# A change to a kernel

A Trainium2 kernel in Tile for eight cores. Each change is traced through the code before it is run; then its result is given, and at the end why.

## The inputs

From the reference program:

~~~python
D_MODEL = 1024
BATCH = 1
SEQ = 2048
DEPTH = 1
CHUNK = 64
N_META = 16
D_CONV = D_MODEL // 2
N_SB_HEADS = 8
SB_HEAD_DIM = 64
D_SB = N_SB_HEADS * SB_HEAD_DIM
D_MIX = D_CONV + D_SB
CONV_WIDTH = 31
Q_BLOCK = 128
D_IN_PROJ = 3 * D_CONV + 4 * D_SB
RMS_EPS = 1e-6
LN_EPS = 1e-5
kernel_name = "hymba_conformer_stickbreaking_trunk"
_drawn_inputs = setup_float32
def setup_float32(seed: int = 0) -> dict:
    key = jax.random.key(0)
    ks = jax.random.split(key, 12)
    f32 = jnp.float32
    nrm = lambda k, shape, s: jax.random.normal(k, shape, f32) * s
    return {
        "x": nrm(ks[0], (BATCH, SEQ, D_MODEL), 1.0),
        "meta_tokens": nrm(ks[1], (N_META, D_MODEL), 1.0),
        "pre_norm_g": 1.0 + nrm(ks[2], (DEPTH, D_MODEL), 0.02),
        "post_norm_g": 1.0 + nrm(ks[3], (DEPTH, D_MODEL), 0.02),
        "w_in": nrm(ks[4], (DEPTH, D_MODEL, D_IN_PROJ), D_MODEL ** -0.5),
        "conv_w": nrm(ks[5], (DEPTH, CONV_WIDTH, D_CONV), CONV_WIDTH ** -0.5),
        "conv_b": nrm(ks[6], (DEPTH, D_CONV), 0.02),
        "conv_ln_g": 1.0 + nrm(ks[7], (DEPTH, D_CONV), 0.02),
        "conv_ln_b": nrm(ks[8], (DEPTH, D_CONV), 0.02),
        "w_pw2": nrm(ks[9], (DEPTH, D_CONV, D_CONV), D_CONV ** -0.5),
        "b_pw2": nrm(ks[10], (DEPTH, D_CONV), 0.02),
        "w_out": nrm(ks[11], (DEPTH, D_MIX, D_MODEL), D_MIX ** -0.5),
    }
def setup_float32(seed=0):
    import zlib
    import numpy as np
    out = dict(_drawn_inputs(seed))
    spreads = {}
    factors = {'post_norm_g': 4.248,
     'conv_b': 3.023,
     'conv_ln_g': 4.783,
     'conv_ln_b': 5.923,
     'b_pw2': 3.341}
    for name, (base, spread) in spreads.items():
        noise = np.random.default_rng([zlib.crc32(name.encode()), seed]).standard_normal(out[name].shape)
        drawn = base * np.exp(spread * noise) if base else spread * noise
        out[name] = __import__('jax').numpy.asarray(drawn.astype(out[name].dtype))
    for name, factor in factors.items():
        out[name] = (out[name] * factor).astype(out[name].dtype)
    return out
def setup_inputs():
    return {k: jnp.asarray(v).astype(jnp.bfloat16) for k, v in setup_float32(0).items()}
~~~

## The kernel

This version passes the check below. Lines that stand in the diff are not repeated here, as marked.

~~~python
import ml_dtypes
import numpy as np
import concourse.bass as bass
from concourse import mybir
DT = mybir.dt
ALU = mybir.AluOpType
AF = mybir.ActivationFunctionType
BF = DT.bfloat16
F32 = DT.float32
GROUPS = [list(range(8))]
NB = 16
A_BLKS = 8
B_BLKS = 7
KPAD = 128
def input_shard_spec():
    return {}
def _bf(a):
    return np.asarray(a, dtype=np.float32).astype(ml_dtypes.bfloat16)
def _consts():
    ident = np.eye(128, dtype=np.float32)
    q = np.arange(128)[:, None]
    k = np.arange(128)[None, :]
    neg = np.where(k < q, 0.0, -30000.0).astype(np.float32)
    m32 = (np.arange(128)[:, None] % 32 == np.arange(32)[None, :]).astype(np.float32)
    ones = np.full((128, 128), 1.0 / 512.0, np.float32)
    cst = np.concatenate([ident, neg, m32, ones], axis=1)
    sel = np.zeros((8, 76, 76), np.float32)
    for r in range(8):
        sel[r] = np.eye(76)
        if r == 0:
            sel[r, 0:30, 0:30] = 0
            for j in range(16):
                sel[r, 60 + j, 14 + j] = 1.0
    return _bf(cst), _bf(sel.reshape(8 * 76, 76))
def kernel(tc, ins, outs):
    nc = tc.nc
    out = outs[0]
    out2 = out[0]
    x = ins["x"][0]
    w_in = ins["w_in"][0]
    cst_np, sel_np = _consts()
    cst_d = nc.inline_tensor(cst_np, name="cst_tab")
    sel_d = nc.inline_tensor(sel_np, name="sel_tab")
    pid = nc.sync.partition_id()
    pidp = nc.gpsimd.partition_id()
    from contextlib import ExitStack
    es = ExitStack()
# ... lines 48 to 56 stand in the diff
    def after(d, first):
        tc.add_manual_dep(d.ins, first.ins.name, mybir.DependencyInfo(mybir.DependencyClass.Sync, mybir.DependencyReason.DATA), reason="dma order")
    warm = t1([1, 8], F32, "warm")
    nc.vector.memset(warm[:], 0.0)
    nc.scalar.activation(out=warm[:], in_=warm[:], func=AF.Sigmoid)
    xo = t1([128, 2, 1024], BF, "xo")
    hm = t1([76, 1024], BF, "hm", "T3")
    xv = x.rearrange("(b r p) d -> p r b d", b=2, r=8, p=128)
    nc.sync.dma_start(out=xo[:, 0, :], in_=xv[:, bass.ds(pid, 1), 0, :].rearrange("p r d -> p (r d)"))
    nc.sync.dma_start(out=xo[:, 1, :], in_=xv[:, bass.ds(pid, 1), 1, :].rearrange("p r d -> p (r d)"))
    nc.sync.dma_start(out=hm[0:30, :], in_=x[bass.ds((pid * 128 + 2018) % 2048, 30), :])
    nc.sync.dma_start(out=hm[30:60, :], in_=x[bass.ds(pid * 128 + 994, 30), :])
    cst = t1([128, 416], BF, "cst")
    nc.scalar.dma_start(out=cst[:], in_=cst_d[:, :])
    ident = cst[:, 0:128]
    negm = cst[:, 128:256]
    m32 = cst[:, 256:288]
    ones = cst[:, 288:416]
    vrow = t1([24, 128], BF, "vrow")
    nc.scalar.dma_start(out=vrow[0:8, :], in_=ins["pre_norm_g"][0].rearrange("(a p) -> a p", p=128))
    nc.scalar.dma_start(out=hm[60:76, :], in_=ins["meta_tokens"][:, :])
    sel = t1([76, 76], BF, "sel")
    nc.sync.dma_start(out=sel[:], in_=sel_d[bass.ds(pid * 76, 76), :])
    for j, nm in enumerate(("conv_b", "conv_ln_g", "conv_ln_b", "b_pw2")):
        nc.gpsimd.dma_start(out=vrow[8 + 4 * j:12 + 4 * j, :], in_=ins[nm][0].rearrange("(a p) -> a p", p=128))
    wnat = t1([31, 512], BF, "wnat")
    nc.gpsimd.dma_start(out=wnat[:], in_=ins["conv_w"][0])
    wglu = t1([128, 8, 1536], BF, "wglu", "G")
    wv_ = w_in.rearrange("(k p) n -> p k n", p=128)
    wqkvg = t1([128, 8, 256], BF, "wqkvg")
    for j in range(4):
        nc.sync.dma_start(out=wqkvg[:, :, 64 * j:64 * j + 64], in_=wv_[:, :, bass.ds(pid * 64 + 1536 + 512 * j, 64)])
    nc.sync.dma_start(out=wglu[:, :, 512:1024], in_=wv_[:, :, 512:1024])
    wpw2 = t1([128, 4, 512], BF, "wpw2")
    pgb = t1([128, 1024], BF, "pgb")
    xr = t1([128, 2, 1024], BF, "xr")
    def late_loads(first):
        after(nc.sync.dma_start(out=wglu[:, :, 1024:1536], in_=wv_[:, :, 1024:1536]), first)
        after(nc.sync.dma_start(out=wpw2[:], in_=ins["w_pw2"][0].rearrange("(k p) n -> p k n", p=128)), first)
        after(nc.sync.dma_start(out=pgb[:], in_=ins["post_norm_g"][0:1, :].to_broadcast([128, 1024])), first)
        for b in range(B_BLKS):
# ... lines 98 to 108 stand in the diff
    rs = t1([128, 3], F32, "rs")
# ... lines 110 to 127 stand in the diff
        for b in range(2):
            pt = PT.tile([128, 8, 128], BF, name="pt", tag="pt")
            for k in range(8):
                nc.tensor.transpose(pt[:, k, :], un[:, b, 128 * k:128 * k + 128], ident)
            lo, hi = (0, 8) if b == 0 else (0, 4)
            nc.vector.tensor_tensor(out=uT[:, b, lo:hi, :], in0=pt[:, lo:hi, :], in1=g8[:, lo:hi].unsqueeze(2).to_broadcast([128, hi - lo, 128]), op=ALU.mult)
            for k in range(hi, 8):
                uT_done = nc.scalar.activation(out=uT[:, b, k, :], in_=pt[:, k, :], func=AF.Copy, scale=g8[:, k:k + 1])
            inc = cc.remote_dma_broadcast_einops(uall[b][:], uT[:, b, :, :].rearrange("p k t -> p (k t)"), remote_sem=cc.sems[b], repeat="R p f -> S p R f")
        for b in range(2):
# ... lines 138 to 159 stand in the diff
            nc.tensor.matmul(pg[:, :, 30:158], w, uT[:, :, k, :], start=False, stop=(k == 7), skip_group_check=True)
        return pg
    def glu_b():
        for cb in range(4):
            pg = glu_mm(512, cb)
            nc.scalar.activation(out=sgb[:, cb, :, :], in_=pg[:], func=AF.Sigmoid)
    def glu_a():
        for cb in range(4):
            pg = glu_mm(0, cb)
            last = nc.vector.tensor_tensor(out=xs[:, cb, :, 0:158], in0=pg[:], in1=sgb[:, cb, :, :], op=ALU.mult)
            yield
# ... lines 171 to 186 stand in the diff
    for r in range(4):
        nc.vector.tensor_copy(wsel[32 * r:32 * r + 32, :, :], wps[32 * r:32 * r + 32, :, :].rearrange("p g (d f) -> p g d f", f=4)[:, :, :, r])
# ... lines 189 to 216 stand in the diff
            if i == 1:
                yield
        nc.scalar.copy(vv[:, 1 + 4 * j:5 + 4 * j, :], pv[:, :, 0:64])
        sg = W2.tile([128, 4, 64], F32, name="sg")
        nc.scalar.activation(out=sg[:], in_=pv[:, :, 64:128], func=AF.Sigmoid)
        nc.vector.tensor_tensor(out=gs[:, 4 * j:4 * j + 4, :], in0=pv[:, :, 64:128], in1=sg[:], op=ALU.mult)
        yield
    NA = 3
# ... lines 225 to 235 stand in the diff
    so_done = {}
    rA = t1([128, 4, 128], BF, "rA")
    rB = t1([128, 4, B_BLKS * 16], BF, "rB")
    rC = t1([128, 4, 128], BF, "rC")
    def chunks(i):
        n = i + 1
        res = []
        while n > 0:
            if n > 4:
                c = 4
            elif n == 4:
                c = 2
            else:
                c = n
# ... lines 250 to 310 stand in the diff
            inc = cc.remote_dma_broadcast_einops(dst, src, remote_sem=recv, rearrange=rearrange, repeat=repeat, sizes=sizes)
            cc.wait_inc(recv, inc, acquire=[dst])
    cT = t1([128, 2, 4, 128], BF, "cT")
    call = t1([128, 8, 512], BF, "call", "WD")
# ... lines 315 to 321 stand in the diff
                                     X[:, g, 320 * cb:320 * cb + 320].rearrange("p (s t) -> p s t", s=2)[:, :, 4 * d:4 * d + 128], start=(d == 0), stop=(d == 7),
                                     tile_position=(0, 32 * g), skip_group_check=True)
# ... lines 324 to 336 stand in the diff
            nc.vector.scalar_tensor_tensor(out=vj[:], in0=mu2[:, 1, 128 * sg_:128 * sg_ + 128], scalar=0.0, in1=ident, op0=ALU.max, op1=ALU.mult, accum_out=vd[:, sg_:sg_ + 1])
# ... lines 338 to 356 stand in the diff
            nc.scalar.activation(out=sl[:, cb, :], in_=yn2[:, cb, :], func=AF.Sigmoid, scale=lng[:, cb:cb + 1], bias=lnb[:, cb:cb + 1])
            nc.vector.tensor_scalar(out=lin[:, cb, :], in0=yn2[:, cb, :], scalar1=lng[:, cb:cb + 1], scalar2=lnb[:, cb:cb + 1], op0=ALU.mult, op1=ALU.add)
        cs = t1([128, 4, 256], BF, "cs")
# ... lines 360 to 366 stand in the diff
            yield
        exch(call[:], cT[:, 1, :, :].rearrange("p c t -> p (c t)"), "c", repeat="R p f -> S p R f")
        yield
# ... lines 370 to 376 stand in the diff
            nc.scalar.activation(out=sg[:], in_=pg[:], func=AF.Sigmoid)
            nc.vector.tensor_tensor(out=gate[:, cb, :, :], in0=pg[:], in1=sg[:], op=ALU.mult)
            yield
        nc.sync.dma_start(out=woc, in_=ins["w_out"][0, 0:512, :].rearrange("(k p) n -> p k n", p=128))
        wosv = ins["w_out"][0, 512:1024, :].rearrange("(h q l) n -> h l q n", h=8, q=4, l=16)
# ... lines 382 to 412 stand in the diff
    yBall_ = t1([128, B_BLKS, 1024], BF, "yBall_", "uall1")
    yAall = yAall_[:]
# ... lines 415 to 460 stand in the diff
~~~

## The check

Each version is built for the chip and then run in the instruction-level simulator with its race detector on. The run must end, and the outputs must be finite and agree with the reference within bounds. A version can fail by a data race, a semaphore race, a deadlock, NaN or inf, wrong values, a read of memory that it has not written, or a refusal by the build. The simulator fills memory that was never written with NaN and refuses most reads of bytes that still belong to an earlier tile. Tile gives a tile its slot at its first write; tiles of one tag take their slots in the order in which the code first writes them, while other ready work may be reordered; a deadlock over slots is found when the kernel is built.

## Change 1, to the kernel above

~~~diff
--- before.py
+++ after.py
@@ -48,9 +48,11 @@
     P1 = es.enter_context(tc.tile_pool(name="const", bufs=1))
     W3 = es.enter_context(tc.tile_pool(name="work", bufs=3))
     W2 = es.enter_context(tc.tile_pool(name="work2", bufs=2))
-    PZ = es.enter_context(tc.tile_pool(name="pz", bufs=4, space=bass.MemoryType.PSUM))
+    PZ = es.enter_context(tc.tile_pool(name="pz", bufs=2, space=bass.MemoryType.PSUM))
     PT = es.enter_context(tc.tile_pool(name="pt", bufs=2, space=bass.MemoryType.PSUM))
     PO = es.enter_context(tc.tile_pool(name="po", bufs=2, space=bass.MemoryType.PSUM))
+    ET = mybir.EngineType
+    es.enter_context(tc.manual_schedule(engines={ET.PE, ET.Activation, ET.DVE}))
     es.enter_context(nc.allow_non_contiguous_dma(reason="small strided loads"))
     def t1(shape, dt, name, tag=None):
         return P1.tile(shape, dt, name=name, tag=tag or name)
@@ -98,11 +100,11 @@
             after(nc.sync.dma_start(out=xr[16 * b:16 * b + 16, 0, :], in_=x[bass.ds(pid * 16 + 128 * (A_BLKS + b), 16), :]), first)
         after(nc.sync.dma_start(out=xr[:, 1, :], in_=x[128 * 15:2048, :]), first)
     vec = t1([128, 24], F32, "vec")
-    g8 = vec[:, 0:8]
+    g8 = t1([128, 8], F32, "g8")
     convb, lng, lnb, bpw = (vec[:, 8 + 4 * j:12 + 4 * j] for j in range(4))
-    vps = PZ.tile([128, 8], BF, name="vps", tag="z")
+    vps = PZ.tile([128, 8], BF, name="vps", tag="m")
     nc.tensor.transpose(vps[:, :], vrow[0:8, :], ident[0:8, 0:8])
-    nc.scalar.copy(g8, vps[:])
+    nc.scalar.activation(out=g8[:], in_=vps[:], func=AF.Copy, scale=32.0)
     mhalf = t1([128, 4], F32, "mhalf")
     nc.gpsimd.memset(mhalf[:], -0.5)
     ss = t1([128, 3], F32, "ss")
@@ -110,18 +112,20 @@
     un = t1([128, 2, 1024], BF, "un", "T1")
     junkh = t1([128, 1024], BF, "junkh", "T5")
     def rstd(c, m):
-        nc.vector.tensor_scalar(out=rs[0:m, c:c + 1], in0=ss[0:m, c:c + 1], scalar1=1.0 / 1024, scalar2=1e-6, op0=ALU.mult, op1=ALU.add)
-        nc.gpsimd.tensor_tensor(out=rs[0:m, c:c + 1], in0=rs[0:m, c:c + 1], in1=mhalf[0:m, 0:1], op=ALU.pow)
+        nc.vector.tensor_scalar(out=rs[0:m, c:c + 1], in0=ss[0:m, c:c + 1], scalar1=1024e-6, scalar2=None, op0=ALU.add)
+        return nc.gpsimd.tensor_tensor(out=rs[0:m, c:c + 1], in0=rs[0:m, c:c + 1], in1=mhalf[0:m, 0:1], op=ALU.pow)
+    uh = t1([76, 1024], BF, "uh", "T4")
     nc.scalar.activation(out=un[:, 0, :], in_=xo[:, 0, :], func=AF.Square, accum_out=ss[:, 0:1])
     rstd(0, 128)
     nc.vector.scalar_tensor_tensor(out=un[:, 1, :], in0=xo[:, 1, :], scalar=1.0, in1=xo[:, 1, :], op0=ALU.mult, op1=ALU.mult, accum_out=ss[:, 1:2])
     rstd(1, 128)
     nc.scalar.activation(out=junkh[0:76, :], in_=hm[:], func=AF.Square, accum_out=ss[0:76, 2:3])
-    rstd(2, 76)
-    for b in range(2):
-        nc.vector.tensor_scalar(out=un[:, b, :], in0=xo[:, b, :], scalar1=rs[:, b:b + 1], scalar2=None, op0=ALU.mult)
-    uh = t1([76, 1024], BF, "uh", "T4")
+    nc.vector.tensor_scalar(out=un[:, 0, :], in0=xo[:, 0, :], scalar1=rs[:, 0:1], scalar2=None, op0=ALU.mult)
+    rs_done = rstd(2, 76)
+    nc.vector.tensor_scalar(out=un[:, 1, :], in0=xo[:, 1, :], scalar1=rs[:, 1:2], scalar2=None, op0=ALU.mult)
     nc.vector.tensor_scalar(out=uh[:], in0=hm[:], scalar1=rs[0:76, 2:3], scalar2=None, op0=ALU.mult)
+    def late_pool(inst):
+        after(inst, rs_done)
     uT = t1([128, 2, 8, 128], BF, "uT")
     uall = [t1([128, 8, 1024], BF, f"uall{b}") for b in range(2)]
     with tc.collective(replica_groups=GROUPS, shared_outs=[uall[0][:], uall[1][:]], sems=2, stream="u") as cc:
@@ -138,22 +142,22 @@
             cc.wait_inc(cc.sems[b], inc, acquire=[uall[b][:]])
     after(nc.sync.dma_start(out=wglu[:, :, 0:512], in_=wv_[:, :, 0:512]), uT_done)
     uav = [uall[b][:].rearrange("p r (k t) -> p r k t", k=8) for b in range(2)]
-    ph = PZ.tile([128, 8, 60], F32, name="ph", tag="z")
-    pm = PZ.tile([128, 8, 16], F32, name="pm", tag="z")
+    ph = PZ.tile([128, 8, 60], F32, name="ph", tag="m")
+    pm = PZ.tile([128, 8, 16], F32, name="pm", tag="m")
     for k in range(8):
         nc.tensor.matmul(ph[:, k, :], uh[:, 128 * k:128 * k + 128], sel[:, 0:60], start=True, stop=True)
         nc.tensor.matmul(pm[:, k, :], uh[:, 128 * k:128 * k + 128], sel[:, 60:76], start=True, stop=True)
     uhT = t1([128, 8, 60], BF, "uhT")
-    nc.vector.tensor_tensor(out=uhT[:], in0=ph[:], in1=g8.unsqueeze(2).to_broadcast([128, 8, 60]), op=ALU.mult)
+    nc.vector.tensor_tensor(out=uhT[:], in0=ph[:], in1=g8[:].unsqueeze(2).to_broadcast([128, 8, 60]), op=ALU.mult)
     umT = t1([128, 8, 128], BF, "umT")
-    nc.gpsimd.memset(umT[:], 0.0)
-    nc.vector.tensor_tensor(out=umT[:, :, 112:128], in0=pm[:], in1=g8.unsqueeze(2).to_broadcast([128, 8, 16]), op=ALU.mult)
+    late_pool(nc.gpsimd.memset(umT[:], 0.0))
+    nc.vector.tensor_tensor(out=umT[:, :, 112:128], in0=pm[:], in1=g8[:].unsqueeze(2).to_broadcast([128, 8, 16]), op=ALU.mult)
     xs = t1([128, 4, 2, 160], BF, "xs")
-    nc.gpsimd.memset(xs[:, :, :, 158:160], 0.0)
+    late_pool(nc.gpsimd.memset(xs[:, :, :, 158:160], 0.0))
     sgb = t1([128, 4, 2, 158], BF, "sgb")
     X = t1([128, 4, 1280], BF, "X", "X")
     def glu_mm(half, cb):
-        pg = PZ.tile([128, 2, 158], F32, name="pg", tag="z")
+        pg = PZ.tile([128, 2, 158], F32, name="pg", tag="m")
         for k in range(8):
             w = wglu[:, k, half + 128 * cb: half + 128 * cb + 128]
             nc.tensor.matmul(pg[:, :, 0:30], w, uhT[:, k, :].rearrange("p (s t) -> p s t", s=2), start=(k == 0), stop=(k == 7), skip_group_check=True)
@@ -171,16 +175,14 @@
         xf = xs[:].rearrange("p c s t -> p (c s t)")
         for r in range(4):
             for g in range(4):
-                nc.sync.dma_start(out=X[32 * r:32 * r + 32, g, 0:1276], in_=xf[32 * g:32 * g + 32, r:r + 1276])
+                q = nc.sync if r < 2 else nc.scalar
+                q.dma_start(out=X[32 * r:32 * r + 32, g, 0:1276], in_=xf[32 * g:32 * g + 32, r:r + 1276])
         late_loads(last)
         yield
     glu_b()
-    vps2 = PZ.tile([128, 24], BF, name="vps2", tag="z")
-    nc.tensor.transpose(vps2[:, :], vrow[:], ident[0:24, 0:24])
-    nc.scalar.copy(vec[:, 8:24], vps2[:, 8:24])
     wrep = t1([31, 16, 4, 32], BF, "wrep", "T2")
-    nc.gpsimd.tensor_copy(wrep[:], wnat[:].rearrange("p (g c) -> p g c", c=32).unsqueeze(2).to_broadcast([31, 16, 4, 32]))
-    wps = PZ.tile([128, 16, 32], F32, name="wps", tag="z")
+    late_pool(nc.gpsimd.tensor_copy(wrep[:], wnat[:].rearrange("p (g c) -> p g c", c=32).unsqueeze(2).to_broadcast([31, 16, 4, 32])))
+    wps = PZ.tile([128, 16, 32], F32, name="wps", tag="m")
     for g in range(16):
         nc.tensor.matmul(wps[:, g, :], wrep[:, g, :, :].rearrange("p f c -> p (f c)"), ident[0:31, 0:32], start=True, stop=True)
     wsel = t1([128, 16, 8], BF, "wsel")
@@ -189,28 +191,33 @@
     WD = t1([128, 128, 32], BF, "WD", "WD")
     nc.gpsimd.tensor_tensor(out=WD[:], in0=wsel[:].rearrange("p g d -> p (g d)").unsqueeze(2).to_broadcast([128, 128, 32]),
                             in1=m32.unsqueeze(1).to_broadcast([128, 128, 32]), op=ALU.mult)
+    vps2 = PZ.tile([128, 24], BF, name="vps2", tag="m")
+    nc.tensor.transpose(vps2[:, :], vrow[:], ident[0:24, 0:24])
+    nc.scalar.copy(vec[:, 8:24], vps2[:, 8:24])
     qk = t1([128, 2048], BF, "qk")
     kT = t1([128, KPAD + 2048], BF, "kT")
     after(nc.gpsimd.memset(kT[64:128, :], 0.0), uT_done)
     vv = t1([128, 17, 64], BF, "vv")
     gs = t1([128, 16, 64], BF, "gs")
-    pkm = PZ.tile([128, 16], F32, name="pkm", tag="z")
+    pkm = PZ.tile([128, 16], F32, name="pkm", tag="m")
     for k in range(8):
         nc.tensor.matmul(pkm[0:64, :], wqkvg[:, k, 64:128], umT[:, k, 112:128], start=(k == 0), stop=(k == 7))
     nc.vector.tensor_copy(kT[0:64, 112:128], pkm[0:64, :])
-    pvm = PZ.tile([128, 64], F32, name="pvm", tag="z")
+    pvm = PZ.tile([128, 64], F32, name="pvm", tag="m")
     for k in range(8):
         nc.tensor.matmul(pvm[:], umT[:, k, :], wqkvg[:, k, 128:192], start=(k == 0), stop=(k == 7))
     nc.vector.tensor_copy(vv[:, 0, :], pvm[:])
     def proj(j):
         b, r0 = j // 2, 4 * (j % 2)
-        pq = PZ.tile([128, 512], F32, name="pq", tag="z")
+        pq = PZ.tile([128, 512], F32, name="pq", tag="m")
         for k in range(8):
             nc.tensor.matmul(pq[:], wqkvg[:, k, 0:128], uav[b][:, r0:r0 + 4, k, :], start=(k == 0), stop=(k == 7))
+            if k == 3:
+                yield
         nc.vector.tensor_copy(kT[0:64, KPAD + 512 * j:KPAD + 512 * j + 512], pq[64:128, :])
         nc.scalar.copy(qk[:, 512 * j:512 * j + 512], pq[:])
         yield
-        pv = PZ.tile([128, 4, 128], F32, name="pv", tag="z")
+        pv = PZ.tile([128, 4, 128], F32, name="pv", tag="m")
         for i in range(4):
             for k in range(8):
                 nc.tensor.matmul(pv[:, i, :], uav[b][:, r0 + i, k, :], wqkvg[:, k, 128:256], start=(k == 0), stop=(k == 7))
@@ -225,11 +232,11 @@
     abufs = []
     for i in range(NA):
         ab = t1([128, KPAD + 2048], BF, f"ab{i}")
-        nc.gpsimd.memset(ab[:, 0:112], 0.0)
+        late_pool(nc.gpsimd.memset(ab[:, 0:112], 0.0))
         abufs.append(ab)
     PB = [t1([128, 2072], F32, f"PB{i}") for i in range(2)]
     for pb_ in PB:
-        nc.gpsimd.memset(pb_[:, 2064:2065], 1.0)
+        late_pool(nc.gpsimd.memset(pb_[:, 2064:2065], 1.0))
     sA = t1([64, 8, 128], BF, "sA")
     sB = t1([64, 8, B_BLKS * 16], BF, "sB")
     sC = t1([16, 4, 128], BF, "sC")
@@ -250,61 +257,73 @@
             res.append(c)
             n -= c
         return res
-    def attn(i):
-        ab = abufs[i % NA]
-        o = PO.tile([128, 64], F32, name="o", tag="o")
+    class Chunk:
+        pass
+    seq = []
+    for i in range(NB):
         hi = KPAD + 128 * (i + 1)
-        Pb = PB[i % 2]
-        base = hi - 2064
-        top = True
         cl = chunks(i)
-        nmm = i + 2
         done = 0
         for ci, n in enumerate(cl):
-            last = ci == len(cl) - 1
-            lo_b = hi - 128 * n
-            lo = lo_b - 16 if last else lo_b
-            w = hi - lo
-            z = PZ.tile([128, 512], F32, name="z", tag="z")
-            nc.tensor.matmul(z[:, 0:w], qk[:, 128 * i:128 * i + 128], kT[:, lo:hi], start=True, stop=not top, skip_group_check=True)
-            if top:
-                nc.tensor.matmul(z[:, w - 128:w], ident, negm, start=False, stop=True, skip_group_check=True)
-            s = W3.tile([128, 512], F32, name="s")
-            nc.scalar.activation(out=s[:, 0:w], in_=z[:, 0:w], func=AF.Sigmoid, scale=-0.125)
-            a0, a1 = lo - base, hi - base
-            nc.vector.tensor_tensor_scan(out=Pb[:, a0:a1][:, ::-1], data0=s[:, 0:w][:, ::-1], data1=s[:, 0:w][:, ::-1],
-                                         initial=(1.0 if top else Pb[:, a1:a1 + 1]), op0=ALU.mult, op1=ALU.bypass)
-            nc.gpsimd.tensor_tensor(out=ab[:, lo:hi], in0=Pb[:, a0 + 1:a1 + 1], in1=Pb[:, a0:a1], op=ALU.subtract)
-            b0 = lo_b // 128 - (1 if last else 0)
-            nb = n + (1 if last else 0)
-            pt = PT.tile([128, 8, 128], BF, name="pt", tag="pt")
-            for j in range(nb):
-                nc.tensor.transpose(pt[:, j, :], ab[:, 128 * (b0 + j):128 * (b0 + j) + 128], ident)
-            aT = W3.tile([128, 5, 128], BF, name="aT")
-            nc.scalar.copy(aT[:, 0:nb, :], pt[:, 0:nb, :])
-            for j in range(nb):
-                nc.tensor.matmul(o[:], aT[:, j, :], vv[:, b0 + j, :], start=(done == 0), stop=(done == nmm - 1))
-                done += 1
-            hi = lo_b
-            top = False
-            if not last:
-                yield
-        sg = W2.tile([128, 64], BF, name="so")
-        so_done[i] = nc.vector.tensor_tensor(out=sg[:], in0=o[:], in1=gs[:, i, :], op=ALU.mult)
+            c = Chunk()
+            c.i, c.first, c.last, c.hi = i, ci == 0, ci == len(cl) - 1, hi
+            c.lo_b = hi - 128 * n
+            c.lo = c.lo_b - 16 if c.last else c.lo_b
+            c.w = c.hi - c.lo
+            c.base = KPAD + 128 * (i + 1) - 2064
+            c.b0 = c.lo_b // 128 - (1 if c.last else 0)
+            c.nb = n + (1 if c.last else 0)
+            c.j0, done = done, done + c.nb
+            seq.append(c)
+            hi = c.lo_b
+    oblk = {}
+    def st_z(c):
+        z = PZ.tile([128, 512], F32, name="z", tag="z")
+        nc.tensor.matmul(z[:, 0:c.w], qk[:, 128 * c.i:128 * c.i + 128], kT[:, c.lo:c.hi], start=True, stop=not c.first, skip_group_check=True)
+        if c.first:
+            nc.tensor.matmul(z[:, c.w - 128:c.w], ident, negm, start=False, stop=True, skip_group_check=True)
+        c.s = W3.tile([128, 512], F32, name="s")
+        nc.scalar.activation(out=c.s[:, 0:c.w], in_=z[:, 0:c.w], func=AF.Sigmoid, scale=-0.125)
+    def st_scan(c):
+        ab, Pb = abufs[c.i % NA], PB[c.i % 2]
+        a0, a1 = c.lo - c.base, c.hi - c.base
+        s = c.s
+        nc.vector.tensor_tensor_scan(out=Pb[:, a0:a1][:, ::-1], data0=s[:, 0:c.w][:, ::-1], data1=s[:, 0:c.w][:, ::-1],
+                                     initial=(1.0 if c.first else Pb[:, a1:a1 + 1]), op0=ALU.mult, op1=ALU.bypass)
+        nc.gpsimd.tensor_tensor(out=ab[:, c.lo:c.hi], in0=Pb[:, a0 + 1:a1 + 1], in1=Pb[:, a0:a1], op=ALU.subtract)
+    def st_T(c):
+        ab = abufs[c.i % NA]
+        pt = PT.tile([128, 8, 128], BF, name="pt", tag="pt")
+        for j in range(c.nb):
+            nc.tensor.transpose(pt[:, j, :], ab[:, 128 * (c.b0 + j):128 * (c.b0 + j) + 128], ident)
+        c.aT = W3.tile([128, 5, 128], BF, name="aT")
+        nc.scalar.copy(c.aT[:, 0:c.nb, :], pt[:, 0:c.nb, :])
+    def st_av(c):
+        if c.first:
+            oblk[c.i] = PO.tile([128, 512], F32, name="ob", tag="o")
+        o = oblk[c.i][:, 0:64]
+        for j in range(c.nb):
+            nc.tensor.matmul(o, c.aT[:, j, :], vv[:, c.b0 + j, :], start=(c.j0 + j == 0), stop=(c.last and j == c.nb - 1))
+    def st_so(c):
+        i = c.i
+        c.so = W2.tile([128, 64], BF, name="so")
+        so_done[i] = nc.vector.tensor_tensor(out=c.so[:], in0=oblk[i][:, 0:64], in1=gs[:, i, :], op=ALU.mult)
+    def st_ps(c):
+        i = c.i
+        obt = oblk[i][:].bitcast(BF)
         if i < 15:
-            ps = PO.tile([64, 128], BF, name="ps", tag="o")
-            nc.tensor.transpose(ps[:], sg[:], ident)
+            ps = obt[0:64, 128:256]
+            nc.tensor.transpose(ps, c.so[:], ident)
             if i < A_BLKS:
-                nc.scalar.copy(sA[:, i, :], ps[:])
+                nc.scalar.copy(sA[:, i, :], ps)
             else:
                 b = i - A_BLKS
-                nc.scalar.copy(sB[:, :, 16 * b:16 * b + 16], ps[:].rearrange("d (s t) -> d s t", t=16))
+                nc.scalar.copy(sB[:, :, 16 * b:16 * b + 16], ps.rearrange("d (s t) -> d s t", t=16))
         else:
-            ps = PO.tile([16, 4, 128], BF, name="ps", tag="o")
+            ps = obt[0:16, 128:640].rearrange("l (q t) -> l q t", q=4)
             for q in range(4):
-                nc.tensor.transpose(ps[:, q, :], sg[:, 16 * q:16 * q + 16], ident)
-            nc.vector.tensor_copy(sC[:], ps[:])
-        yield
+                nc.tensor.transpose(ps[:, q, :], c.so[:, 16 * q:16 * q + 16], ident)
+            nc.vector.tensor_copy(sC[:], ps)
     def exch(dst, src, stream, rearrange=None, repeat=None, sizes=None):
         with tc.collective(replica_groups=GROUPS, shared_outs=[dst], sems=1, stream=stream) as cc:
             (recv,) = cc.sems
@@ -315,7 +334,7 @@
     def conv_path():
         yy = t1([128, 4, 2, 256], BF, "yy", "T1")
         for cb in range(4):
-            pc = PZ.tile([128, 2, 128], F32, name="pc", tag="z")
+            pc = PZ.tile([128, 2, 128], F32, name="pc", tag="m")
             for d in range(8):
                 for g in range(4):
                     nc.tensor.matmul(pc[32 * g:32 * g + 32, :, :], WD[:, (cb * 4 + g) * 8 + d, :],
@@ -324,13 +343,13 @@
             nc.scalar.activation(out=yy[:, cb, 0, :], in_=pc[:].rearrange("p s t -> p (s t)"), func=AF.Identity, bias=convb[:, cb:cb + 1])
             nc.scalar.activation(out=yy[:, cb, 1, :], in_=pc[:].rearrange("p s t -> p (s t)"), func=AF.Square, bias=convb[:, cb:cb + 1])
             yield
-        pst = PZ.tile([128, 2, 256], F32, name="pst", tag="z")
+        pst = PZ.tile([128, 2, 256], F32, name="pst", tag="m")
         for cb in range(4):
             nc.tensor.matmul(pst[:].rearrange("p a t -> p (a t)"), ones, yy[:, cb, :, :].rearrange("p a t -> p (a t)"), start=(cb == 0), stop=(cb == 3))
-        mu2 = t1([128, 2, 256], F32, "mu2")
+        mu2 = t1([128, 3, 256], F32, "mu2")
+        nc.scalar.copy(mu2[:, 2, :], pst[:, 0, :])
         nc.scalar.activation(out=mu2[:, 0, :], in_=pst[:, 0, :], func=AF.Square)
         nc.vector.tensor_tensor(out=mu2[:, 1, :], in0=pst[:, 1, :], in1=mu2[:, 0, :], op=ALU.subtract)
-        yield
         vd = t1([128, 2], F32, "vd")
         vj = t1([128, 128], BF, "vj")
         for sg_ in range(2):
@@ -338,19 +357,22 @@
         vr = t1([128, 2], F32, "vr")
         nc.vector.tensor_scalar(out=vr[:], in0=vd[:], scalar1=1e-5, scalar2=None, op0=ALU.add)
         nc.gpsimd.tensor_tensor(out=vr[:], in0=vr[:], in1=mhalf[:, 0:2], op=ALU.pow)
+        yield
         nc.vector.tensor_scalar(out=vr[:], in0=vr[:], scalar1=512.0, scalar2=None, op0=ALU.mult)
         dd = t1([128, 2, 2, 128], BF, "dd")
         for sg_ in range(2):
             nc.vector.tensor_scalar(out=dd[:, 0, sg_, :], in0=ident, scalar1=vr[:, sg_:sg_ + 1], scalar2=None, op0=ALU.mult)
             nc.vector.scalar_tensor_tensor(out=dd[:, 1, sg_, :], in0=ident, scalar=vr[:, sg_:sg_ + 1], in1=dd[:, 0, sg_, :], op0=ALU.mult, op1=ALU.subtract)
-        prl = PZ.tile([128, 256], F32, name="prl", tag="z")
+        prl = PZ.tile([128, 256], F32, name="prl", tag="m")
         for h in range(2):
             nc.tensor.matmul(prl[:], ones, dd[:, h, :, :].rearrange("p s t -> p (s t)"), start=(h == 0), stop=(h == 1))
         yield
         yn = t1([128, 4, 256], F32, "yn", "T2")
-        nc.vector.tensor_tensor(out=yn[:], in0=yy[:, :, 0, :], in1=pst[:, 0, :].unsqueeze(1).to_broadcast([128, 4, 256]), op=ALU.subtract)
+        nc.vector.tensor_tensor(out=yn[:], in0=yy[:, :, 0, :], in1=mu2[:, 2, :].unsqueeze(1).to_broadcast([128, 4, 256]), op=ALU.subtract)
+        yield
         yn2 = t1([128, 4, 256], BF, "yn2", "T3")
         nc.vector.tensor_tensor(out=yn2[:], in0=yn[:], in1=prl[:].unsqueeze(1).to_broadcast([128, 4, 256]), op=ALU.mult)
+        yield
         sl = t1([128, 4, 256], BF, "sl", "T4")
         lin = t1([128, 4, 256], BF, "lin", "T5")
         for cb in range(4):
@@ -360,7 +382,7 @@
         nc.vector.tensor_tensor(out=cs[:], in0=lin[:], in1=sl[:], op=ALU.mult)
         yield
         for co in range(4):
-            pp = PZ.tile([128, 2, 128], F32, name="pp", tag="z")
+            pp = PZ.tile([128, 2, 128], F32, name="pp", tag="m")
             for k in range(4):
                 nc.tensor.matmul(pp[:], wpw2[:, k, 128 * co:128 * co + 128], cs[:, k, :], start=(k == 0), stop=(k == 3))
             nc.vector.scalar_tensor_tensor(out=cT[:, :, co, :], in0=pp[:], scalar=bpw[:, co:co + 1], in1=gate[:, co, :, :], op0=ALU.add, op1=ALU.mult)
@@ -370,7 +392,7 @@
     gate = t1([128, 4, 2, 128], BF, "gate")
     def gate_path():
         for cb in range(4):
-            pg = PZ.tile([128, 2, 128], F32, name="pgt", tag="z")
+            pg = PZ.tile([128, 2, 128], F32, name="pgt", tag="m")
             for k in range(8):
                 nc.tensor.matmul(pg[:], wglu[:, k, 1024 + 128 * cb:1024 + 128 * cb + 128], uT[:, :, k, :], start=(k == 0), stop=(k == 7))
             sg = W2.tile([128, 2, 128], F32, name="sgt")
@@ -382,31 +404,36 @@
         for h in range(8):
             nc.sync.dma_start(out=wos[16 * h:16 * h + 16, :, :], in_=wosv[h])
         yield
-    def outproj(m, cl, rs_, xres, y, start_after):
-        pz = [PZ.tile([128, 512], F32, name="po", tag="z") for _ in range(2)]
+    def outproj(m, cl, rs_, xres, y, res):
+        pz = [PZ.tile([128, 512], F32, name="po", tag="m") for _ in range(2)]
         for k in range(4):
             for h in range(2):
-                mm = nc.tensor.matmul(pz[h][0:m, :], cl(k), woc[:, k, 512 * h:512 * h + 512], start=(k == 0), stop=False)
-                if k == 0:
-                    after(mm, start_after)
-        for k in range(4):
-            for h in range(2):
+                nc.tensor.matmul(pz[h][0:m, :], cl(k), woc[:, k, 512 * h:512 * h + 512], start=(k == 0), stop=False)
+            if k == 1:
+                yield
+        yield
+        for h in range(2):
+            for k in range(4):
                 nc.tensor.matmul(pz[h][0:m, :], rs_[:, k, :], wos[:, k, 512 * h:512 * h + 512], start=False, stop=(k == 3))
+            if h == 0 and y is yA:
+                yield
         sq = W2.tile([128, 2], F32, name="sq")
         tt = W2.tile([128, 1024], BF, name="tt")
         for h in range(2):
             nc.scalar.activation(out=tt[0:m, 512 * h:512 * h + 512], in_=pz[h][0:m, :], func=AF.Square, accum_out=sq[0:m, h:h + 1])
-        r = W2.tile([128, 2], F32, name="rr")
-        nc.vector.tensor_tensor(out=r[0:m, 0:1], in0=sq[0:m, 0:1], in1=sq[0:m, 1:2], op=ALU.add)
-        nc.vector.tensor_scalar(out=r[0:m, 1:2], in0=r[0:m, 0:1], scalar1=1.0 / 1024, scalar2=1e-6, op0=ALU.mult, op1=ALU.add)
-        nc.gpsimd.tensor_tensor(out=r[0:m, 1:2], in0=r[0:m, 1:2], in1=mhalf[0:m, 0:1], op=ALU.pow)
+        r = W2.tile([128, 1], F32, name="rr")
+        nc.vector.tensor_scalar(out=r[0:m, :], in0=sq[0:m, 0:1], scalar1=sq[0:m, 1:2], scalar2=1024e-6, op0=ALU.add, op1=ALU.add)
+        nc.gpsimd.tensor_tensor(out=r[0:m, :], in0=r[0:m, :], in1=mhalf[0:m, 0:1], op=ALU.pow)
+        if y is yA:
+            yield
         y = tt if y is None else y
-        nc.vector.scalar_tensor_tensor(out=tt[0:m, 0:512], in0=pz[0][0:m, :], scalar=r[0:m, 1:2], in1=pgb[0:m, 0:512], op0=ALU.mult, op1=ALU.mult)
-        nc.scalar.activation(out=tt[0:m, 512:1024], in_=pz[1][0:m, :], func=AF.Copy, scale=r[0:m, 1:2])
-        nc.vector.tensor_tensor(out=y[:, 0:512], in0=tt[0:m, 0:512], in1=xres[:, 0:512], op=ALU.add)
+        nc.scalar.activation(out=tt[0:m, 512:1024], in_=pz[1][0:m, :], func=AF.Copy, scale=r[0:m, 0:1])
+        nc.vector.scalar_tensor_tensor(out=tt[0:m, 0:512], in0=pz[0][0:m, :], scalar=r[0:m, 0:1], in1=pgb[0:m, 0:512], op0=ALU.mult, op1=ALU.mult)
+        nc.vector.tensor_tensor(out=y[0:m, 0:512], in0=tt[0:m, 0:512], in1=xres[:, 0:512], op=ALU.add)
         nc.vector.tensor_tensor(out=tt[0:m, 512:1024], in0=tt[0:m, 512:1024], in1=pgb[0:m, 512:1024], op=ALU.mult)
-        nc.vector.tensor_tensor(out=y[:, 512:1024], in0=tt[0:m, 512:1024], in1=xres[:, 512:1024], op=ALU.add)
-        return y
+        nc.vector.tensor_tensor(out=y[0:m, 512:1024], in0=tt[0:m, 512:1024], in1=xres[:, 512:1024], op=ALU.add)
+        res.append(y)
+        yield
     yA = t1([128, 1024], BF, "yA")
     yB = t1([B_BLKS * 16, 1024], BF, "yB")
     yAall_ = t1([128, 8, 1024], BF, "yAall_", "uall0")
@@ -415,46 +442,84 @@
     yBall = yBall_[:]
     cB = t1([128, 4, B_BLKS, 16], BF, "cB")
     callv = call[:].rearrange("p r (c t) -> p r c t", c=4)
+    wo = t1([128, 8, 1024], BF, "wo", "G")
+    woc, wos = wo[:, 0:4, :], wo[:, 4:8, :]
     def drain(g):
         for _ in g:
             pass
-    def out_a():
-        outproj(128, lambda k: cT[:, 0, k, :], rA[:], xo[:, 0, :], yA[:], so_done[7])
+    def copy_c():
+        nc.gpsimd.tensor_copy(cB[:], callv[:, 0:B_BLKS, :, bass.ds(pidp * 16, 16)].rearrange("p b c t -> p c b t"))
+        nc.vector.tensor_scalar(out=pgb[:], in0=pgb[:], scalar1=32.0, scalar2=None, op0=ALU.mult)
+        yield
+    def send_a():
+        exch(rA[:], sA[:].rearrange("d s t -> d (s t)"), "s", rearrange="R (q l) (S f) -> S (R l) q f", sizes={"q": 4, "l": 16})
+        yield
+    def send_b():
+        exch(rB[:], sB[:].rearrange("d s t -> d (s t)"), "s", rearrange="R (q l) (S f) -> S (R l) q f", sizes={"q": 4, "l": 16})
+        yield
+    def send_c():
+        exch(rC[:].rearrange("p q t -> p (q t)"), sC[:].rearrange("l q t -> l (q t)"), "s", repeat="R l f -> S (R l) f")
+        yield
+    def send_ya():
         exch(yAall, yA[:], "y", repeat="R p f -> S p R f")
         nc.sync.dma_start(out=out2[0:1024, :].rearrange("(r p) d -> p r d", p=128), in_=yAall)
         yield
-    def copy_c():
-        nc.gpsimd.tensor_copy(cB[:], callv[:, 0:B_BLKS, :, bass.ds(pidp * 16, 16)].rearrange("p b c t -> p c b t"))
-        yield
-    wo = t1([128, 8, 1024], BF, "wo", "G")
-    woc, wos = wo[:, 0:4, :], wo[:, 4:8, :]
-    pr = [proj(j) for j in range(4)]
-    fill = [pr[1], glu_a(), pr[2], gate_path(), pr[3], conv_path(), copy_c(), out_a()]
-    def step():
-        while fill:
-            try:
-                next(fill[0])
-                return
-            except StopIteration:
-                fill.pop(0)
-    drain(pr[0])
-    for i in range(NB):
-        if i in (4, 8, 12):
-            drain(pr[i // 4])
-        if i == 15:
-            while fill:
-                step()
-        for _ in attn(i):
-            if i < 15:
-                step()
-        if i == 7:
-            exch(rA[:], sA[:].rearrange("d s t -> d (s t)"), "s", rearrange="R (q l) (S f) -> S (R l) q f", sizes={"q": 4, "l": 16})
-        if i == 14:
-            exch(rB[:], sB[:].rearrange("d s t -> d (s t)"), "s", rearrange="R (q l) (S f) -> S (R l) q f", sizes={"q": 4, "l": 16})
-            outproj(B_BLKS * 16, lambda k: cB[:, k, :, :].rearrange("p b t -> p (b t)"), rB[:], xr[0:B_BLKS * 16, 0, :], yB[:], so_done[14])
-            exch(yBall, yB[:], "y", repeat="R (b t) f -> S (R t) b f", sizes={"b": B_BLKS, "t": 16})
-            nc.sync.dma_start(out=out2[1024:1024 + 128 * B_BLKS, :].rearrange("(b p) d -> p b d", p=128), in_=yBall)
-    exch(rC[:].rearrange("p q t -> p (q t)"), sC[:].rearrange("l q t -> l (q t)"), "s", repeat="R l f -> S (R l) f")
-    yC = outproj(128, lambda k: callv[:, 7, k, :], rC[:], xr[:, 1, :], None, so_done[15])
-    nc.sync.dma_start(out=out2[1920:2048, :], in_=yC[:])
+    def send_yb():
+        exch(yBall, yB[:], "y", repeat="R (b t) f -> S (R t) b f", sizes={"b": B_BLKS, "t": 16})
+        nc.sync.dma_start(out=out2[1024:1024 + 128 * B_BLKS, :].rearrange("(b p) d -> p b d", p=128), in_=yBall)
+        yield
+    resC = []
+    P = [proj(j) for j in range(4)]
+    GA, GT, CV = glu_a(), gate_path(), conv_path()
+    OA = outproj(128, lambda k: cT[:, 0, k, :], rA[:], xo[:, 0, :], yA, [])
+    OB = outproj(B_BLKS * 16, lambda k: cB[:, k, :, :].rearrange("p b t -> p (b t)"), rB[:], xr[0:B_BLKS * 16, 0, :], yB, [])
+    OC = outproj(128, lambda k: callv[:, 7, k, :], rC[:], xr[:, 1, :], None, resC)
+    CC, SA, SB, SC, SYA, SYB = copy_c(), send_a(), send_b(), send_c(), send_ya(), send_yb()
+    plan = {}
+    def put(t0, g, n):
+        for k in range(n):
+            plan.setdefault(t0 + k, []).append(g)
+    put(0, P[1], 4)
+    put(4, GA, 5)
+    put(8, P[2], 4)
+    put(12, CV, 11)
+    put(17, P[3], 4)
+    put(21, GT, 5)
+    put(18, SA, 1)
+    put(25, CV, 5)
+    put(32, CC, 1)
+    put(32, OA, 5)
+    put(37, SYA, 1)
+    put(43, SB, 1)
+    put(44, OB, 2)
+    put(46, OB, 1)
+    put(47, SYB, 1)
+    put(48, SC, 1)
+    put(49, OC, 3)
+    LT = 2
+    LA = 3
+    drain(P[0])
+    nch = len(seq)
+    for t in range(nch + LA + 4):
+        if t < nch:
+            st_z(seq[t])
+        if 0 <= t - LA < nch:
+            st_av(seq[t - LA])
+        p = t - LA - 1
+        if 0 <= p < nch and seq[p].last:
+            st_ps(seq[p])
+        for g in plan.pop(t, ()):
+            next(g, None)
+        if t < nch:
+            st_scan(seq[t])
+        if 0 <= t - LA < nch and seq[t - LA].last:
+            st_so(seq[t - LA])
+        if 0 <= t - LT < nch:
+            st_T(seq[t - LT])
+    for t in sorted(plan):
+        for g in plan[t]:
+            next(g, None)
+    for g in [*P, GA, GT, CV, CC, OA, OB, OC, SA, SB, SC, SYA, SYB]:
+        assert next(g, None) is None
+    nc.sync.dma_start(out=out2[1920:2048, :], in_=resC[0][:])
     es.close()
~~~

### Trace

1. Hunks in order.
- PSUM pool PZ drops from 4 to 2 buffers and is split into tags "z" and "m". PE, ACT and DVE go under `manual_schedule`.
- `g8` becomes its own tile, scaled by 32. `rstd` drops the 1/1024. `uh` moves up, and `late_pool` orders the Pool memsets after `rs_done`.
- ph, pm, pg, wps, vps, vps2, pkm, pvm, pq and pv move to tag "m". `vps2` moves later. Half of the X DMAs go to the ACT queue. `proj` gains a yield.
- `attn` is split into stages st_z, st_scan, st_T, st_av, st_so and st_ps. `ob` and `ps` share one bank.
- `conv_path` loses one yield and gains three, and `mu2` gains a third plane holding the mean.
- gate_path's pg moves to "m". `outproj` becomes a generator with its r changed.
- The driver becomes a `plan` table of `put(t0, g, n)`.

2. Space. PZ has two tags of 2 banks each, PT has 2 and PO has 2, which is 8 banks. `pt` is 8·128·2 = 2048 bytes and `ob` is 512·4 = 2048 bytes, so one bank each. In SBUF `g8` adds 32 bytes and `mu2` adds 1 KiB. The growth is small.

3. Scaling. Is the factor of 1024 kept? `rs` is now (ss + 1024e-6)^-0.5, which is the old value divided by 32. `scale=32.0` on `g8` restores it in uT, uhT and umT. In `outproj` the same loss is made good by `scalar1=32.0` on `pgb` in `copy_c`, run at t=32 ahead of OA in plan[32]. OB and OC come later, so the arithmetic closes.

4. Chunk count. chunks(i) for n=1..8 gives 1,1,1,2,2,2,2,3 entries, 14 in all (seq 0..13). For n=9..12 it gives 3,3,3,4 (to 26), for n=13..15 it gives 4 each (to 38), and n=16 gives 4,4,4,2,2 (39..43). So nch = 44.
- Block 7 ends at seq 13 and its st_ps runs at t=17; SA is at 18.
- Block 14 ends at 38, st_ps at 42; SB is at 43.
- Block 15 ends at 43, st_ps at 47; SC is at 48.
All three sends come after their copies.

5. Projections. P takes four steps (k==3, after the qk copy, after i==1, end). P[1] ends at t=3 and block 4 starts at seq 5. P[2] ends at 11 and block 8 starts at 14. P[3] ends at 20 and block 12 starts at 27. These are in order.

6. Tags under program order. `ob` of block 0 is live from t=3 to st_ps at t=4, block 1 takes the other slot at t=4, and block 2 asks at t=5, after block 0's copy. `z` is read by its sigmoid in the same stage. `aT` is written in st_T and read at the next t, with 3 buffers. No PE instruction waits for a slot freed only by a later PE instruction here.

7. Attention operands. In st_ps, `ps` lies at bf16 columns 128.. of the `ob` bank, beyond the 64 fp32 columns holding `o`. The transpose clears the bank's has_written bits, but the block's group has stopped and st_so has read `o`, on which `c.so` depends. That is harmless by the Trainium skill's PSUM page: `first_mm` clears bits, not data.

8. conv_path steps, counted by yields.
- Steps 1-4: `pc` for cb 0..3.
- Step 5: `pst`, `mu2`, `vd`, and the Pool pow on `vr`, then the new yield. The old yield after `mu2` is removed.
- Step 6: `vr` times 512, `dd`, `prl`.
- Step 7: `yn`. Step 8: `yn2`. Step 9: the sl/lin loop and `cs`.
- Steps 10-13: `pp` for co 0..3, with the yield inside the loop.
- Step 14: `exch(call...)`.
Fourteen steps in all, while the plan grants 11 + 5 = 16.

9. Are unseen yields possible between those? Lines 324-336, 338-356 and 360-366 all stand in the diff, and lines 337 and 357-359 are printed. None holds another yield, so 9 steps precede the first `pp`, not 11.

10. Tag "m" with these steps. `prl` is written at t=17 and read by `yn2` at t=19. P[3]'s `pq` takes the other slot at t=17 and is copied out at t=18, so `pv` at t=19 finds one free. `pst` is fully read within step 5, since `yn` now reads `mu2[:, 2, :]`. No blockage arises.

11. Does `gate` exist when conv_path uses it? `put(12, CV, 11)` gives CV t=12..22, so step 10 falls at t=21 and step 11 at t=22. Step 10 issues `nc.vector.scalar_tensor_tensor(out=cT[:, :, co, :], in0=pp[:], ..., in1=gate[:, co, :, :], ...)` with co=0. The only writer of `gate` is gate_path, `nc.vector.tensor_tensor(out=gate[:, cb, :, :], ...)`, started by `put(21, GT, 5)`.

12. Order inside t=21. `plan.setdefault(t0 + k, []).append(g)` keeps call order, and the CV put precedes the GT put, so plan[21] is [CV, GT]. `for g in plan.pop(t, ())` runs CV first. The read of gate[:,0] is therefore traced before any write of `gate`. At t=22 the list is again [CV, GT], so co=1 reads gate[:,1] before GT's second step writes it. co=2 and co=3 run at t=25 and 26, after GT's cb=3 at t=24.

13. Could reordering or an earlier start rescue this? CV and GT are fresh generators, and only P[0] is drained before the loop. GT has no earlier put. Reader and writer are both DVE instructions, and DVE is in the manually scheduled set. Even a dependency tracker would see a read followed by a write, so the write must wait for the read. The removed `fill` list ran gate_path to exhaustion before conv_path; nothing replaces that order. `gate` has its own tag, so no earlier tile supplies bytes.

14. Remaining places. OA yields 5 times, matching `put(32, OA, 5)`. OB and OC yield 3 times each, and OC's last step at t=51 runs in the leftover loop. `woc` is loaded in GT's fifth step at t=25, after the last wglu read at t=24, and OA reads it from t=32. `call` is exchanged at t=27 and `copy_c` reads it at t=32. The closing assert cannot notice a miscount, since a bare `yield` also returns None.

15. Forecast. The fault at t=21 is certain on every schedule: cT's co=0 and co=1 take `gate` planes that nothing has written. Tile gives the slot at first write, so this read meets a tile without contents or address. It should be met as a read of unwritten memory; a builder complaint, or NaN carried into cT, is the next likeliest form.

Verdict before the run: it reads memory that it has not written, or goes out of bounds (chance of passing: 5 in 100).

### Result

The version read memory that it had not written, or went out of bounds.

~~~text
concourse.bass_interp.WorkerFailure: Worker process crashed during simulation: 1 (exit code 1), 2 (exit code 1), 3 (exit code 1), 4 (exit code 1), 5 (exit code 1), 6 (exit code 1), 7 (exit code 1), 8 (exit code 1)
Worker 1 raised RuntimeError: Attempt to read data for sbuf tensor gate_380 (id: 54) accessed memory that's uninitialized
(The other workers' errors are in this exception's `raised`, and on stderr.)
~~~

## Trying a fix

Steps 9 and 11 to 13 found it: `gate_380` in the message is `gate`, read by CV's tenth and eleventh steps at t=21 and t=22. Granting nine steps first leaves `pp` to `put(25, CV, 5)`, after GT's writes at t=21..24.

~~~diff
--- before.py
+++ after.py
@@ -483,5 +483,5 @@
     put(4, GA, 5)
     put(8, P[2], 4)
-    put(12, CV, 11)
+    put(12, CV, 9)
     put(17, P[3], 4)
     put(21, GT, 5)
~~~

CV now pauses after `cs` at t=20, GT writes all four planes of `gate` by t=24, and the fourteen steps of CV end at t=29, before `copy_c` and OA at t=32. At t=25 GT's load step and the first `pp` add no conflict over tag "m". The counts of the other generators match. The main risk is a second fault in the exchanges or slots that the early crash hid. Chance of passing: 87 in 100.

The patched version passed the check.

The pass confirms the patch: `cT` is now formed only from filled planes of `gate`. It was not run on a chip. The patch cures the fault. It moves steps 10 and 11 of `conv_path` from t=21 and t=22 to t=25 and t=26, and so its last three steps from t=25..27 to t=27..29. By the code, placing `put(21, GT, 5)` above the CV line would also do, since plan[21] and plan[22] would become [GT, CV]; no run tested that.

## Why change 1 failed

The rule comes from the check: a read before any write is refused for a DVE operand such as `gate` here. Code order decides here: Tile takes dependencies in the order in which the code is traced, so a write traced after a read of the same bytes waits for that read. Reader and writer are also both DVE instructions, and DVE is in the manually scheduled set, but the order would hold without that. In the original kernel the same `cT` line was protected by the `fill` list, which exhausted `gate_path()` before `conv_path()`. By the code, a chip would multiply leftover SBUF bytes into `cT` for co=0 and 1 (not run).

The trace in hindsight. The forecast was right, for the right cause. Steps 8 and 9 decided it with the step count, and steps 11 and 12 turned that count into an order. Step 15 is off in "a tile without contents or address": the build gave `gate` a place, since the simulator reported a read of an sbuf tensor. The result settles that step's doubt about the form: it was a refused read, not a builder complaint or a NaN. The patched version passed, so no second fault lay behind this one in the check.

To carry over. When generators are advanced by a fixed table of step counts, under a manual schedule or not, count each generator's yields up to the first read of another's output and compare the trip numbers, including the order within one trip.
